# A two-layer transformer trunk with spatial gating, attention and feed-forward blocks

A Trainium2 kernel in raw Bass, and a series of changes to it. Each change is traced through the code, then its result is given.

Each engine runs its own instruction stream inside one block, and hand-counted semaphores order every exchange between them. The SP queue streams weight quarters into `w_raw`, and each of these weights and each activation that it multiplies is used as a high and a low part, so that TensorE accumulates the three products high-high, high-low and low-high in the banks of `ps`. Between sublayers TensorE transposes `x_sb` into the banks listed in `X_BANK`, and the evacuation scales the tiles by the gain column in `gpre` and splits them into `act_hi` and `act_lo`. At the start, `first_ticks` interleaves these transposes with the first products while VectorE and ScalarE evacuate in `first_fill`. GpSimd builds the identity matrix and raises the means to the power -0.5 for the normalisations.

## The inputs

The reference program's inputs, by name, type and shape:

~~~text
x: float32 [1, 256, 2048]
norm_pre_mix: float32 [2, 2048]
norm_post_mix: float32 [2, 2048]
norm_pre_ffn: float32 [2, 2048]
norm_post_ffn: float32 [2, 2048]
ab_w_in: float32 [1, 2048, 5120]
sgu_ln_g: float32 [1, 1024]
sgu_ln_b: float32 [1, 1024]
sgu_w: float32 [1, 8, 128, 128]
sgu_b: float32 [1, 8, 128]
ab_w_out: float32 [1, 2048, 2048]
sb_w_in: float32 [1, 2048, 6144]
sb_w_out: float32 [1, 2048, 2048]
ffn_w1: float32 [2, 2048, 8192]
ffn_w2: float32 [2, 8192, 2048]
~~~

## The kernel

This version passes the check below. Parts that the changes do not touch are left out, as marked.

~~~python
from contextlib import ExitStack
import numpy as np
import concourse.bass as bass
from concourse import mybir
F32 = mybir.dt.float32
F32R = mybir.dt.float32r
ALU = mybir.AluOpType
ACT = mybir.ActivationFunctionType
AX = mybir.AxisListType
P = 128
T = 256
TB = T // P
D = 2048
KT = D // P
NC = 512
TICKS = KT // 2
QUARTERS = 4
RING = 4
A_W = D // 2
GROUPS = A_W // P
LAYERS = 2
POWERS_TO_X = (1, 5, 8, 11)
X_BANK = (6, 7, 4, 5, 2, 3, 6, 7)
DFF = 4 * D
FGROUPS = DFF // D
HG = 4
L0_HEADS = 8
L1_GROUPS = 4
SCALE = float(P) ** -0.5
RMS_EPS = 1e-6
LN_EPS = 1e-5
TRI = 3 * P
FAR = 1e30
ROW_HALVES = [(b, slice(h * D // 2, (h + 1) * D // 2)) for b in range(TB) for h in range(2)]
X_PARTS = 4
U_IN0, U_OUT0, U_FFN0, U_IN1, U_OUT1, U_FFN1, UNITS = 0, 10, 14, 46, 58, 62, 94
OUT_ORDER = ([(u, s) for u in range(3) for s in range(6)] + [(u, s) for u in range(3) for s in (6, 7)]
             + [(3, s) for s in range(8)])
OUT_BUF = [0, 1, 2, 0]
OUT_POST = {20: 0, 22: 1, 24: 2}
GATE, GATE_HI, GATE_LO = (5, 7, 10, 12), (6, 9, 11, 13), (6, 9, 11, 13)
MIX = (1, 2, 8, 9)
TURNS_GATE = {9: 3, 11: 2, 13: 3, 14: 4, 15: 4}
TURNS_L0 = {11: 4, 12: 4, 13: 4, 14: 4}
TURNS_L1 = {9: 2, 10: 2, 11: 4, 12: 2, 13: 4, 14: 2}
TURNS_K = {17: 4, 18: 4, 19: 4, 20: 4}
def shape_constants():
    p = np.arange(P)[:, None]
    j = np.arange(P)[None, :]
    dist = np.concatenate([p - j, p + P - j, p - j], axis=1)
    causal = dist >= 0
# ... lines 52 to 56 left out
    suffix = np.where(p >= j, -1.0, 0.0)
    return np.concatenate([suffix, -np.ones((P, P)), far, count, mask], axis=1).astype(np.float32)
def trunk_kernel(nc, x_in, pre_mix, post_mix, pre_ffn, post_ffn, ab_w_in, ln_g, ln_b, sgu_w, sgu_b,
                 ab_w_out, sb_w_in, sb_w_out, ffn_w1, ffn_w2, shapes, out):
    ctx = ExitStack()
    with ctx:
        def sb(name, shape, dt=F32):
            return ctx.enter_context(nc.sbuf_tensor(name, shape, dt))
        def sem(name):
            return ctx.enter_context(nc.semaphore(name))
# ... lines 67 to 92 left out
        bna = sb("bna", [P, TB, 2])
        mx = sb("mx", [P, 2, HG])
        den = sb("den", [P, 2, HG])
        rden = sb("rden", [P, 2, HG])
        ps = ctx.enter_context(nc.psum_tensor("ps", [P, 8, 512], F32))
        ident = cst[:, 0:P]
        far_c, count_c, mask_c = (cst[:, 3 * P + i * TRI:3 * P + (i + 1) * TRI] for i in range(3))
        act_hi, act_lo = act_pair[:, :, 0, :], act_pair[:, :, 1, :]
        va_n = y_sb[:, 0, :].rearrange("p (b c) -> p b c", b=TB)
        uT = y_sb[:, 1, :].rearrange("p (f t) -> p f t", t=T)
        sgu_nat = v_sb[:, :, :].rearrange("p b (g j) -> p (b g) j", j=P)
        sgu_bb = v_sb[:, :, :].rearrange("p b (g j) -> p (b g) j", j=P)
        sgu_wT = zs[:, :, :].rearrange("p h c -> p (h c)")[:, 0:GROUPS * P].rearrange("p (g i) -> p g i", i=P)
        gain_rows = tmp[0:4 * KT, HG - 1, 0:P]
        q_flat, k_flat = (t[:, :, :].rearrange("p h t -> p (h t)").rearrange("p (b n) -> p b n", b=TB)
                          for t in (qT, kT))
        relu_tok, sq_tok, sq_T = q_flat, k_flat, qT
        q_tok, k_tok = k_flat, y_sb[:, 0, 0:T * HG].rearrange("p (b n) -> p b n", b=TB)
        junk = tmp[:, 0:HG, :].rearrange("p h c -> p (h c)")
        junk_x = zs[:, 0:HG, :].rearrange("p h c -> p (h c)")
        gated = [junk[:, i * 512:(i + 1) * 512].rearrange("p (g t) -> p g t", t=T) for i in (1, 2)]
        lng_b, lnb_b = gpost[:, 0:A_W], gpost[:, A_W:D]
        def bank2(b):
            return ps[:, 2 * b:2 * b + 2, :]
        s_x = [sem(f"s_x{i}") for i in range(8)]
        s_zero = sem("s_zero")
        s_id = sem("s_id")
        s_cst = sem("s_cst")
        s_row0 = sem("s_row0")
        s_rows = sem("s_rows")
        s_sguw = sem("s_sguw")
        s_sgub = sem("s_sgub")
        s_bias = sem("s_bias")
        raw_landed = [sem(f"raw_landed{i}") for i in range(QUARTERS)]
        s_kt = [sem(f"s_kt{i}") for i in range(3)]
        s_even = {t: sem(f"s_even{t}") for t in (2, 4, 6)}
        s_kt_hi = sem("s_kt_hi")
        s_kt_lo = sem("s_kt_lo")
        s_gp = sem("s_gp")
        s_out = sem("s_out")
# ... lines 133 to 139 left out
        s_half = sem("s_half")
        s_warm = sem("s_warm")
        s_mean = sem("s_mean")
        s_pow = sem("s_pow")
        s_prepT = sem("s_prepT")
        s_prep = sem("s_prep")
        s_ssx = sem("s_ssx")
        s_ssy = sem("s_ssy")
        s_yg = sem("s_yg")
        s_ysum = sem("s_ysum")
        s_yl = sem("s_yl")
        s_xupd = sem("s_xupd")
        s_dve = sem("s_dve")
        s_tr = sem("s_tr")
        s_tr0 = sem("s_tr0")
        s_ehi0 = sem("s_ehi0")
        s_elo0 = sem("s_elo0")
        s_ehi = sem("s_ehi")
        s_elo = sem("s_elo")
        s_y0 = sem("s_y0")
        f_relu, f_sq, f_turned, f_hi, f_half = (sem(n) for n in ("f_relu", "f_sq", "f_turned", "f_hi", "f_half"))
        s_ln = sem("s_ln")
        s_mix, s_sgt, s_gate, s_ghi, s_glo = (sem(n) for n in ("s_mix", "s_sgt", "s_gate", "s_ghi", "s_glo"))
        s_turned = sem("s_turned")
        s_sc = sem("s_sc")
        s_zs = sem("s_zs")
        s_sm = sem("s_sm")
        s_ex = sem("s_ex")
        s_pn = sem("s_pn")
        s_pT = sem("s_pT")
        s_pc = sem("s_pc")
        s_ab = sem("s_ab")
        s_sp = sem("s_sp")
        s_sums = sem("s_sums")
        s_sphi = sem("s_sphi")
        s_splo = sem("s_splo")
        s_S = sem("s_S")
        s_e = sem("s_e")
        s_a = sem("s_a")
        s_o = sem("s_o")
        s_ohi = sem("s_ohi")
        s_olo = sem("s_olo")
        block = ctx.enter_context(nc.Block())
        @block.sync
        def _(sp):
            def load_quarter(u, q, w, k0, col):
                if not (isinstance(u, int) and u == 0):
                    sp.wait_ge(lo_ready, 8 * u + (2 * q - 6))
                src = w[bass.ds(k0 + 4 * P * q, 4 * P), bass.ds(col, NC)].rearrange("(k p) n -> p k n", p=P)
                sp.dma_start(w_raw[:, q, :, :], src).then_inc(raw_landed[q], 16)
            def load_unit(u, w, k0, col):
                for q in range(QUARTERS):
                    load_quarter(u, q, w, k0, col)
# ... lines 193 to 201 left out
            def load_gain(gain, layer, free_after):
                sp.wait_ge(post_done, free_after)
                sp.dma_start(gpost[:, :], gain[layer:layer + 1, :].partition_broadcast(P)
                             ).then_inc(s_gp, 16)
            def load_ffn(u0, layer):
                w1, w2 = ffn_w1[layer], ffn_w2[layer]
                with sp.Fori(0, FGROUPS - 1) as g:
                    with sp.Fori(0, 4) as j:
                        load_unit(u0 + 8 * g + j, w1, 0, (4 * g + j) * NC)
                    with sp.Fori(0, 4) as j:
                        load_unit(u0 + 8 * g + 4 + j, w2, g * D, j * NC)
                load_gain(post_ffn, layer, u0 + 1)
                g = FGROUPS - 1
                with sp.Fori(0, 4) as j:
                    load_unit(u0 + 8 * g + j, w1, 0, (4 * g + j) * NC)
                with sp.Fori(0, 4) as j:
                    load_unit(u0 + 8 * g + 4 + j, w2, g * D, j * NC)
            def load_x(i):
                cols = slice(i * D // 8, (i + 1) * D // 8)
                sp.dma_start(x_sb[:, :, cols], x_in[0][:, cols].rearrange("(b p) d -> p b d", p=P)
                             ).then_inc(s_x[i], 16)
            def load_first(kt, signal):
                sp.dma_start(w_raw[:, 0, kt, :], ab_w_in[0][P * kt:P * (kt + 1), 2 * NC:3 * NC]).then_inc(signal, 16)
            def load_tick(t, signal):
                src, at = ab_w_in[0][2 * P * t:2 * P * (t + 1), 2 * NC:3 * NC], 2 * (t % 2)
                sp.dma_start(w_raw[:, t // 2, at:at + 2, :], src.rearrange("(k p) n -> p k n", p=P)
                             ).then_inc(signal, 16)
            load_x(0)
            load_first(0, s_kt[0])
            load_first(1, s_kt[1])
            load_x(1)
            load_first(2, s_kt[2])
            load_first(3, raw_landed[0])
            for t in range(2, TICKS):
                load_x(t)
                load_tick(t, raw_landed[t // 2] if t % 2 else s_even[t])
            sp.dma_start(sgu_nat, sgu_w[0].rearrange("g i j -> i g j")).then_inc(s_sguw, 16)
            sp.dma_start(lng_b, ln_g[0:1, :].partition_broadcast(P)).then_inc(s_sgub, 16)
            sp.dma_start(lnb_b, ln_b[0:1, :].partition_broadcast(P)).then_inc(s_sgub, 16)
            load_unit(1, ab_w_in[0], 0, 3 * NC)
            sp.dma_start(cst[:, P:], shapes[:, :]).then_inc(s_cst, 16)
            for u, c in ((2, 0), (3, 1)):
                load_unit(u, ab_w_in[0], 0, c * NC)
            sp.wait_ge(s_prepT, 4)
            sp.dma_start(v_sb[:, :, :].rearrange("p b n -> p (b n)"),
                         sgu_b[0:1].rearrange("o g i -> o (g i)").partition_broadcast(P)).then_inc(s_bias, 16)
            with sp.Fori(0, 2) as g:
                for i in range(3):
                    load_unit(4 + 3 * g + i, ab_w_in[0], 0, (4 + 2 * i + g) * NC)
            load_gain(post_mix, 0, 5)
            load_out(U_OUT0, ab_w_out[0])
            load_ffn(U_FFN0, 0)
            with sp.Fori(0, L1_GROUPS) as g:
                for i in range(3):
                    load_unit(U_IN1 + 3 * g + i, sb_w_in[0], 0, (4 * i + g) * NC)
            load_gain(post_mix, 1, U_IN1)
            load_out(U_OUT1, sb_w_out[0])
            load_ffn(U_FFN1, 1)
            def store(b, first, end, done):
                sp.wait_ge(s_xupd, 2 * X_PARTS * 3 + done)
                cols = slice(first * D // (2 * X_PARTS), end * D // (2 * X_PARTS))
                sp.dma_start(out[0, b * P:(b + 1) * P, cols], x_sb[:, b, cols]).then_inc(s_out, 16)
            stores = ((0, 0, 4, 2), (0, 4, 8, 4), (1, 0, 4, 6), (1, 4, 6, 7), (1, 6, 7, 8), (1, 7, 8, 9))
            for b, first, end, done in stores:
                store(b, first, end, done)
            sp.wait_ge(s_out, 16 * len(stores))
        @block.gpsimd
        def _(pool):
            nc.gpsimd.memset(rs_bc[:, :], 0.0).then_inc(s_warm, 1)
            nc.gpsimd.memset(neg_half[:, :], -0.5).then_inc(s_half, 1)
            nc.gpsimd.memset(ident, 0.0).then_inc(s_zero, 1)
            pool.wait_ge(s_zero, 1)
            nc.gpsimd.affine_select(out=ident, in_=ident, compare_op=ALU.not_equal, fill=1.0, base=0,
                                    pattern=[[-1, P]], channel_multiplier=1).then_inc(s_id, 1)
            pool.wait_ge(s_half, 1)
            done = 0
            def power(cols):
                nonlocal done
                done += 1
                pool.wait_ge(s_mean, done)
                nc.gpsimd.tensor_tensor(rst[:, cols], rst[:, cols], neg_half[:, 0:cols.stop - cols.start], ALU.pow
                                        ).then_inc(s_pow, 1)
            rs_y0, rs_y1, rs_x, rs_ln = slice(2, 3), slice(3, 4), slice(6, 8), slice(8, 10)
            power(rs_x)
            pool.wait_ge(s_sguw, 16)
            nc.gpsimd.affine_select(out=sgu_nat, in_=sgu_nat, compare_op=ALU.is_ge, fill=0.0, base=0,
                                    pattern=[[0, GROUPS], [-1, P]], channel_multiplier=1).then_inc(s_tril, 1)
            power(rs_ln)
            for layer in range(LAYERS):
                for cols in (rs_y0, rs_y1, rs_x):
                    power(cols)
                pool.wait_ge(s_xupd, 2 * X_PARTS * (2 * layer + 1))
                nc.gpsimd.memset(y_sb[:, :, :], 0.0).then_inc(s_y0, 1)
                for cols in (rs_y0, rs_y1, rs_x) if layer == 0 else (rs_y0, rs_y1):
                    power(cols)
        @block.scalar
        def _(act):
# ... lines 299 to 308 left out
            def conv_at(u, t):
                if t < 4:
                    conv(u, t + 4)
                elif not (isinstance(u, int) and u == UNITS - 1):
                    conv(u + 1, t - 4)
            def unit(u, post, extras=None, first=1):
                for t in range(first, TICKS):
                    for f in (extras or {}).get(t, []):
# ... lines 317 to 323 left out
            def unit_finished(u):
                act.wait_ge(pe_ticks, 8 * u + 8)
            def nothing():
                pass
            def split_pair(k, j, part):
                for i in range(2):
                    kt = 2 * j + i
                    last = nc.scalar.activation(act_hi[:, kt, part], ps[:, X_BANK[j], i * T + part.start:i * T + part.stop],
                                                ACT.Copy, scale=gpre[:, k * KT + kt:k * KT + kt + 1])
                return last
            def split_block0(k, part):
                act.wait_ge(s_tr0, 2 * k - 1 + part)
                for j in ((0, 1), (2,))[part]:
                    last = split_pair(k, j, slice(0, P))
                last.then_inc(s_ehi0, 1)
            def evacuate(k, j):
                act.wait_ge(s_tr, 8 * k + j + 1)
                part = slice(P, T) if k and j < 3 else slice(0, T)
                split_pair(k, j, part).then_inc(s_ehi, 1)
            def fill(k, u):
                for j in range(8):
# ... lines 345 to 349 left out
            def first_fill():
                def first_kt(kt, landed, done):
                    act.wait_ge(landed, 16)
                    nc.scalar.activation(w_hi[:, kt // 2, kt % 2, :], w_raw[:, 0, kt, :], ACT.Copy).then_inc(done, 1)
                first_kt(0, s_kt[0], s_kt_hi)
                first_kt(1, s_kt[1], hi_ready)
                first_kt(2, s_kt[2], s_kt_hi)
                act.wait_ge(s_prep, 1)
                act.wait_ge(s_ehi, 1)
                evacuate(0, 1)
                first_kt(3, raw_landed[0], hi_ready)
                for j in (2, 3):
                    evacuate(0, j)
                    conv(0, j)
                for j, half in ((4, 0), (5, 2), (6, 1), (7, 3)):
                    conv(0, j)
                    evacuate(0, j)
                    squares_x_half(0, half)
            squares = [0, 0]
            def junk_free():
                for semaphore, n in zip((s_ssx, s_ssy), squares):
                    if n:
                        act.wait_ge(semaphore, n)
            def squares_x_half(k, i):
# ... lines 374 to 376 left out
                else:
                    for semaphore in (s_x[4:8] if i % 2 else s_x[0:4]):
                        act.wait_ge(semaphore, 16)
                junk_free()
# ... lines 381 to 388 left out
            def transition(k, u, source, ready):
                ready(0)
                square_y(source[0], 3, 0)
                if k < 4:
                    conv(u, 0)
                    conv(u, 1)
                    split_block0(k, 0)
                if k == 2:
                    conv(u, 2)
                ready(1)
                square_y(source[1], 3, 1)
                if k < 4:
                    if k != 2:
                        conv(u, 2)
                    split_block0(k, 1)
                    fill(k, u)
            def l0_exp(grp):
                act.wait_ge(s_sm, 4 * grp + 4)
                nc.scalar.activation(zs[:, :, :], zs[:, :, :], ACT.Exp).then_inc(s_ex, 1)
            def l0_copy_pT(n):
                act.wait_ge(s_pT, n + 1)
                b = 2 * (n % 2)
                nc.scalar.activation(tmp[:, b:b + 2, :], ps[:, 4 + b:6 + b, 0:TRI], ACT.Copy).then_inc(s_pc, 1)
            def o_hi(n, b, tile):
                act.wait_ge(s_o, n + 1)
                nc.scalar.activation(hid_hi[:, bass.ds(tile, 2), :],
                                     ps[:, 6 + b, :].rearrange("p (h t) -> p h t", t=T), ACT.Copy).then_inc(s_ohi, 1)
            def l0_extras(grp):
                return {3: [lambda: l0_exp(grp)], 8: [lambda: l0_copy_pT(2 * grp), lambda: l0_copy_pT(2 * grp + 1)],
                        10: [lambda: o_hi(2 * grp, 0, 8 + 4 * grp), lambda: o_hi(2 * grp + 1, 1, 8 + 4 * grp + 2)]}
# ... lines 419 to 427 left out
            def l1_soft_hi(b, grp):
                act.wait_ge(s_sp, 2 * grp + (b + 1))
                if b == 1:
                    act.wait_ge(s_S, 2 * grp + 1)
                nc.scalar.activation(soft_hi[:, :, :], tmp[:, 2 * b:2 * b + 2, :], ACT.Copy).then_inc(s_sphi, 1)
            def l1_weights(b, grp):
                z = zs[:, 2 * b:2 * b + 2, :]
                act.wait_ge(s_e, 2 * grp + (b + 1))
                nc.scalar.activation(z, z, ACT.Exp).then_inc(s_a, 1)
# ... lines 437 to 441 left out
            def qkv_group(u, extras):
                for i in range(3):
                    unit(u + i, nothing, {t - 8 * i: f for t, f in extras.items() if 8 * i < t <= 8 * i + 8})
# ... lines 445 to 463 left out
            def ffn(u0, layer):
# ... lines 465 to 482 left out
                def group_up(g):
                    for j in range(4):
                        unit(u0 + 8 * g + j, lambda: squares_of(g, j), {3: [lambda: split_hi(g, j - 1)]} if j else None)
# ... lines 486 to 494 left out
                group_up(FGROUPS - 1)
                total = [junk[:, b * NC:(b + 1) * NC] for b in range(TB)]
                u = u0 + 8 * (FGROUPS - 1) + 4
                def ready(b, j=3):
                    act.wait_ge(s_ysum, 8 * layer + 2 * j + b + 1)
                for j in range(3):
                    def post(j=j):
                        for b in range(TB):
                            ready(b, j)
                            square_y(total[b], j, b)
                    unit(u + j, post, {3: [lambda: split_hi(FGROUPS - 1, 3)]} if j == 0 else None)
                for t in range(1, 4):
                    conv_at(u + 3, t)
                transition(2 * layer + 2, u + 4, total, ready)
            def load_gain_rows(i, g, l, signal):
                act.dma_start(tmp[i * KT:(i + 1) * KT, HG - 1, 0:P], g[l].rearrange("(k p) -> k p", p=P)
                              ).then_inc(signal, 16)
            load_gain_rows(0, pre_mix, 0, s_row0)
            act.wait_ge(s_half, 1)
            nc.scalar.activation(warm[:, :], neg_half[:, :], ACT.Gelu)
            act.wait_ge(s_prepT, 1)
            nc.scalar.activation(gpre[:, 0:KT], ps[:, 0, 0:KT], ACT.Copy).then_inc(s_prep, 1)
            first_fill()
            for i, (g, l) in enumerate(((pre_ffn, 0), (pre_mix, 1), (pre_ffn, 1))):
                load_gain_rows(i + 1, g, l, s_rows)
            def gelu_v(j):
                unit_finished(j)
                act.wait_ge(s_pow, 1)
                for b in range(TB):
                    last = nc.scalar.activation(va_n[:, b, j * NC:(j + 1) * NC], ps[:, 2 * j + b, :], ACT.Gelu,
                                                scale=rst[:, 6 + b:7 + b])
                last.then_inc(act_post, 1)
            def gelu_u(j):
# ... lines 528 to 532 left out
            def gate_hi(m):
                act.wait_ge(s_gate, m + 1)
                nc.scalar.activation(hid_hi[:, 2 * m:2 * m + 2, :],
                                     gated[m % 2], ACT.Copy).then_inc(s_ghi, 1)
            def small_parts():
                act.wait_ge(s_prepT, 2)
                nc.scalar.activation(gpre[:, KT:4 * KT], ps[:, 5, KT:4 * KT], ACT.Copy).then_inc(s_prep, 1)
                act.wait_ge(s_prepT, 4)
                act.wait_ge(s_ssx, 4)
# ... lines 542 to 551 left out
            def suffix_matrices():
                act.wait_ge(s_cst, 16)
                nc.scalar.activation(sum_mats[:, :], cst[:, P:3 * P], ACT.Copy).then_inc(s_sums, 1)
# ... lines 555 to 560 left out
        def _(dve):
            steps, powers = [0], [0]
            def chain(ins):
                steps[0] += 1
                ins.then_inc(s_dve, 1)
                dve.wait_ge(s_dve, steps[0])
# ... lines 567 to 571 left out
            def conv_at(u, t):
                if t < 4:
                    conv(u, t + 4)
                elif not (isinstance(u, int) and u == UNITS - 1):
                    conv(u + 1, t - 4)
            def unit(u, post, extras=None, first=1):
                for t in range(first, TICKS):
                    for f in (extras or {}).get(t, []):
# ... lines 580 to 582 left out
                for f in (extras or {}).get(TICKS, []):
                    f()
                if not (isinstance(u, int) and u == UNITS - 1):
                    conv(u + 1, 4)
            def unit_finished(u):
                dve.wait_ge(pe_ticks, 8 * u + 8)
            def rsqrt(dst, src, scale, eps):
                nc.vector.tensor_scalar(dst, src, scale, eps, ALU.mult, ALU.add).then_inc(s_mean, 1)
                powers[0] += 1
                dve.wait_ge(s_pow, powers[0])
            def raise_power(ins):
                ins.then_inc(s_mean, 1)
                powers[0] += 1
                return powers[0]
            def update_x(k, b, power, parts):
                dve.wait_ge(s_pow, power)
                dve.wait_ge(s_yl, 2 * k - 1 + b)
                for i in parts:
                    update_cols(b, slice(i * D // X_PARTS, (i + 1) * D // X_PARTS))
            def update_cols(b, cols):
                nc.vector.scalar_tensor_tensor(x_sb[:, b, cols], y_sb[:, b, cols], rst[:, 2 + b:3 + b],
                                               x_sb[:, b, cols], ALU.mult, ALU.add).then_inc(s_xupd, 1)
            def split_pair(k, j, part):
                for i in range(2):
                    kt = 2 * j + i
                    last = nc.vector.scalar_tensor_tensor(
                        act_lo[:, kt, part], ps[:, X_BANK[j], i * T + part.start:i * T + part.stop],
                        gpre[:, k * KT + kt:k * KT + kt + 1], act_hi[:, kt, part].bitcast(F32), ALU.mult, ALU.subtract)
                return last
            def split_block0(k):
                dve.wait_ge(s_ehi0, 2 * k - 1)
                split_pair(k, 0, slice(0, P)).then_inc(s_elo0, 1)
            def evacuate(k, j):
                dve.wait_ge(s_ehi, 8 * k + j + 1)
                part = slice(P, T) if k and j == 0 else slice(0, T)
                split_pair(k, j, part).then_inc(s_elo, 1)
            def fill(k, u):
                for j in range(1, 8):
                    if 2 <= j < 5:
                        conv(u, j)
                    evacuate(k, j)
                    if j == 5:
                        mean_x(k)
            def first_fill():
                def first_kt(kt, converted, n, done):
                    dve.wait_ge(converted, n)
                    nc.vector.tensor_tensor(w_lo[:, kt // 2, kt % 2, :], w_raw[:, 0, kt, :],
                                            w_hi[:, kt // 2, kt % 2, :].bitcast(F32), ALU.subtract).then_inc(done, 1)
                first_kt(0, s_kt_hi, 1, s_kt_lo)
                evacuate(0, 0)
                first_kt(1, hi_ready, 1, lo_ready)
                first_kt(2, s_kt_hi, 2, s_kt_lo)
                evacuate(0, 1)
                first_kt(3, hi_ready, 2, lo_ready)
                for j in (2, 3):
                    evacuate(0, j)
                    conv(0, j)
                for j in range(4, TICKS):
                    conv(0, j)
                    evacuate(0, j)
# ... lines 643 to 666 left out
            def transition(k, u, take):
                dve.wait_ge(s_ssy, 8 * (k - 1) + 6)
                chain(nc.vector.tensor_reduce(rst[:, 0:2], ssy[:, :, 0:3], AX.X, ALU.add))
                chain(nc.vector.tensor_scalar(rst[:, 0:2], rst[:, 0:2], 1.0 / D, RMS_EPS, ALU.mult, ALU.add))
                def mean_y(b):
                    dve.wait_ge(s_ssy, 8 * (k - 1) + 7 + b)
                    return raise_power(nc.vector.tensor_scalar(rst[:, 2 + b:3 + b], ssy[:, b, 3:4], 1.0 / D,
                                                               rst[:, b:b + 1], ALU.mult, ALU.add))
                take(0, 0)
                power = mean_y(0)
                take(0, 1)
                held = X_PARTS if k in (1, 3) else X_PARTS - 1
                update_x(k, 0, power, range(held))
                if k < 4:
                    conv(u, 0)
                if k in (1, 3):
                    split_block0(k)
                take(1, 0)
                update_x(k, 0, power, range(held, X_PARTS))
                power = mean_y(1)
                take(1, 1)
                if k == 2:
                    split_block0(k)
                dve.sem_inc(post_done, 1)
                if k == 4:
                    update_x(k, 1, power, range(X_PARTS - 1))
                    for half in range(2):
                        update_cols(1, slice(D - (2 - half) * D // 8, D - (1 - half) * D // 8))
                    return
                update_x(k, 1, power, range(3))
                evacuate(k, 0)
                conv(u, 1)
                update_x(k, 1, power, range(3, X_PARTS))
                fill(k, u)
# ... lines 701 to 705 left out
            def halves(t):
                return t[:, :, 0:P], t[:, :, P:TRI]
            def l0_max(grp):
                dve.wait_ge(s_zs, 4 * grp + 4)
                for i, z in enumerate(halves(zs)):
                    nc.vector.tensor_reduce(mx[:, i, :], z, AX.X, ALU.max).then_inc(s_sm, 1)
# ... lines 712 to 716 left out
            def l0_count(grp):
                dve.wait_ge(s_ex, grp + 1)
                chain(nc.vector.tensor_tensor(zs[:, :, :], zs[:, :, :],
                                              count_c.unsqueeze(1).broadcast_to([P, HG, TRI]), ALU.mult))
# ... lines 721 to 727 left out
            def o_lo(n, b, tile):
                dve.wait_ge(s_ohi, n + 1)
                nc.vector.tensor_tensor(hid_lo[:, bass.ds(tile, 2), :], ps[:, 6 + b, :].rearrange("p (h t) -> p h t", t=T),
                                        hid_hi[:, bass.ds(tile, 2), :].bitcast(F32), ALU.subtract).then_inc(s_olo, 1)
            def l0_extras(grp):
                return {1: [lambda: l0_max(grp)], 2: [lambda: l0_less_max(grp)], 4: [lambda: l0_count(grp)],
                        5: [lambda: l0_normalise(grp)],
                        10: [lambda: o_lo(2 * grp, 0, 8 + 4 * grp), lambda: o_lo(2 * grp + 1, 1, 8 + 4 * grp + 2)]}
            def l1_scores(h, grp):
                dve.wait_ge(s_sc, 4 * grp + (L0_HEADS + h + 1))
                nc.vector.tensor_tensor(zs[:, h, :], ps[:, 4 + h, 0:TRI], mask_c, ALU.add).then_inc(s_zs, 1)
# ... lines 739 to 756 left out
            def qkv_group(u, extras, q_plan, scores):
                def scaled(i, dst, factor=None):
                    unit_finished(u + i)
                    for b in range(TB):
# ... lines 761 to 799 left out
            def ffn(u0, layer):
                f0 = 16 * layer
                def turn_squares(g, j):
                    dve.wait_ge(f_sq, f0 + 4 * g + (j + 1))
                    turn(sq_T, sq_tok, range(0, 6))
# ... lines 805 to 813 left out
                def group_up(g):
                    for j in range(4):
                        unit(u0 + 8 * g + j, lambda: turn_squares(g, j), turned(g, j - 1) if j else None)
# ... lines 817 to 822 left out
                def group_down(g):
                    for j in range(4):
                        unit(u0 + 8 * g + 4 + j, lambda: add_y(g, j), turned(g, 3) if j == 0 else None)
# ... lines 826 to 841 left out
                def gained(j, b):
                    dve.wait_ge(s_gp, 16 * k)
                    cols = slice(j * NC, (j + 1) * NC)
                    return nc.vector.tensor_tensor(y_sb[:, b, cols], total[b], gpost[:, cols], ALU.mult)
                for j in range(3):
                    def post(j=j):
# ... lines 848 to 852 left out
                        gained(j, 1).then_inc(post_done, 1)
                    unit(u3 + j, post, turned(FGROUPS - 1, 3) if j == 0 else None)
                for t in range(1, 4):
                    conv_at(u3 + 3, t)
                def take(b, step):
                    if step == 0:
                        if b == 0:
                            dve.wait_ge(s_block0, k)
                            dve.wait_ge(post_done, u3 + 3)
                        else:
                            unit_finished(u3 + 3)
                        complete(3, b)
                    else:
                        gained(3, b).then_inc(s_yl, 1)
                        dve.wait_ge(s_yl, 2 * k - 1 + b)
                transition(k, u3 + 4, take)
            dve.wait_ge(s_prep, 1)
            dve.wait_ge(s_tr, 1)
            for i in range(2):
                last = nc.vector.tensor_scalar(act_hi[:, i, :], ps[:, X_BANK[0], i * T:(i + 1) * T], gpre[:, i:i + 1], None,
                                               ALU.mult)
            last.then_inc(s_ehi, 1)
            first_fill()
            def stats_v(j):
                dve.wait_ge(act_post, j + 1)
                for b in range(TB):
                    last = nc.vector.bn_stats(bn[:, b, j, :], va_n[:, b, j * NC:(j + 1) * NC])
                last.then_inc(post_done, 1)
            def layernorm_v(step):
                if step == 0:
                    dve.wait_ge(post_done, 2)
                    for b in range(TB):
                        chain(nc.vector.bn_aggr(bna[:, b, :], bn[:, b, :, :]))
                    rsqrt(rst[:, 8:10], bna[:, :, 1], 1.0, LN_EPS)
                    for b in range(TB):
                        nc.vector.tensor_scalar(va_n[:, b, :], va_n[:, b, :], bna[:, b, 0:1], rst[:, 8 + b:9 + b],
                                                ALU.subtract, ALU.mult).then_inc(s_ln, 1)
                else:
                    dve.wait_ge(s_ln, step + 1)
                    dve.wait_ge(s_sgub, 32)
                    g = (lng_b if step == 1 else lnb_b).unsqueeze(1).broadcast_to([P, TB, A_W])
                    nc.vector.tensor_tensor(va_n, va_n, g, ALU.mult if step == 1 else ALU.add).then_inc(s_ln, 1)
            def turn_u(j):
                dve.wait_ge(act_post, 3 + j)
            def turns_u(j):
                dst, src = uT[:, 4 * j:4 * j + 4, :], (q_flat, k_flat)[j]
                plan = turns({t: 4 for t in range(1, 5)}, dst, src)
                return {**plan, 4: [lambda: turn(dst, src, range(12, 16)).then_inc(post_done, 1)]}
            mixed = junk[:, 0:512].rearrange("p (g c i) -> p g c i", g=2, i=P)
            def gate(m):
# ... lines 903 to 935 left out
        def _(pe):
            def mm(dst, lhsT, rhs, start, stop):
                return nc.tensor.matmul(dst, lhsT, rhs, start=start, stop=stop, skip_group_check=True)
# ... lines 939 to 949 left out
            def closing_ticks(buf, u, k):
                for b in range(TB):
                    for s in range(4, TICKS):
                        if b == 0:
                            pe.wait_ge(lo_ready, 8 * u + s + 1)
                        if b == 1 and s == 7 and k < 4:
                            pe.wait_ge(s_xupd, 2 * X_PARTS * (k - 1) + 1)
                            for j in range(2):
                                last = transpose_pair(j, 0)
                            last.then_inc(s_tr0, 1)
                        for i in range(2):
                            kt = 2 * s + i
                            dst, tok, slot = ps[:, 2 * buf + b, :], slice(b * P, (b + 1) * P), s % RING
                            mm(dst, hid_hi[:, kt, tok], w_hi[:, slot, i, :], False, False)
                            mm(dst, hid_hi[:, kt, tok], w_lo[:, slot, i, :], False, False)
                            last = mm(dst, hid_lo[:, kt, tok], w_hi[:, slot, i, :], False, kt == KT - 1)
                        if b == 1:
                            last.then_inc(pe_ticks, 1)
                    if b == 0:
                        last.then_inc(s_block0, 1)
            def first_ticks():
                def products(s, i, act, w):
                    for b in range(TB):
                        last = mm(ps[:, b, :], act[:, 2 * s + i, b * P:(b + 1) * P], w[:, s, i, :],
                                  s == 0 and i == 0 and act is act_hi and w is w_hi, False)
                    return last
                def first_pair(j):
                    pe.wait_ge(s_x[j], 16)
                    for b in range(TB):
                        last = transpose_pair(j, b)
                    last.then_inc(s_tr, 1)
                first_pair(0)
                warm_up(2, P)
                pe.wait_ge(s_ehi, 1)
                pe.wait_ge(s_kt_hi, 1)
                products(0, 0, act_hi, w_hi)
                pe.wait_ge(s_kt_lo, 1)
                products(0, 0, act_hi, w_lo)
                pe.wait_ge(s_elo, 1)
                products(0, 0, act_lo, w_hi)
                first_pair(1)
                pe.wait_ge(hi_ready, 1)
                products(0, 1, act_hi, w_hi)
                products(0, 1, act_lo, w_hi)
                pe.wait_ge(lo_ready, 1)
                products(0, 1, act_hi, w_lo).then_inc(pe_ticks, 1)
                pe.wait_ge(s_kt_hi, 2)
                pe.wait_ge(s_ehi, 2)
                products(1, 0, act_hi, w_hi)
                pe.wait_ge(s_kt_lo, 2)
                products(1, 0, act_hi, w_lo)
                late_transposes(0, 1)
                pe.wait_ge(hi_ready, 2)
                products(1, 1, act_hi, w_hi)
                pe.wait_ge(s_elo, 2)
                for i in range(2):
                    products(1, i, act_lo, w_hi)
                late_transposes(0, 2)
                pe.wait_ge(lo_ready, 2)
                products(1, 1, act_hi, w_lo).then_inc(pe_ticks, 1)
                pe.wait_ge(hi_ready, 3)
                pe.wait_ge(s_ehi, 3)
                for i in range(2):
                    products(2, i, act_hi, w_hi)
                pe.wait_ge(s_elo, 3)
                for i in range(2):
                    products(2, i, act_lo, w_hi)
                pe.wait_ge(lo_ready, 3)
                for i in range(2):
                    last = products(2, i, act_hi, w_lo)
                last.then_inc(pe_ticks, 1)
            def opening_ticks(k, u, buf):
                for s in range(2):
                    pe.wait_ge(hi_ready, 8 * u + s + 1)
                    pe.wait_ge(s_ehi, 8 * k + s + 1)
                    for i in range(2):
                        mm(ps[:, 2 * buf + 1, :], act_hi[:, 2 * s + i, P:T], w_hi[:, s, i, :], s == 0 and i == 0, False)
# ... lines 1027 to 1041 left out
                last.then_inc(pe_ticks, 1)
            def unit(u, buf, hi=act_hi, lo=act_lo, fresh=None, extras=None, before=None, closing=None):
                need = u if fresh is not None else u - 1
                if not (isinstance(need, int) and need <= 0):
# ... lines 1046 to 1062 left out
            def transpose_pair(j, b):
                for i in range(2):
                    kt = 2 * j + i
                    last = nc.tensor.transpose(ps[:, X_BANK[j], i * T + b * P:i * T + (b + 1) * P],
                                               x_sb[:, b, kt * P:(kt + 1) * P], ident)
                return last
            def transposes(k, u):
                def updated(b, j):
                    pe.wait_ge(s_xupd, 2 * X_PARTS * (k - 1) + X_PARTS * b + j // 2 + 1)
                def keep_busy(bank, n):
                    for _ in range(n):
                        mm(ps[:, bank, :], hid_hi[:, 0, 0:P], hid_hi[:, 0:2, :], True, True)
                def block0_hi(s):
                    for i in range(2):
                        mm(ps[:, 0, :], act_hi[:, 2 * s + i, 0:P], w_hi[:, s, i, :], s == 0 and i == 0, False)
# ... lines 1078 to 1097 left out
                for j in (0, 1):
                    transpose_pair(j, 1).then_inc(s_tr, 1)
                pe.wait_ge(hi_ready, 8 * u + 3)
                pe.wait_ge(s_ehi0, 2 * k)
                block0_hi(2)
                updated(1, 2)
                for j in (2, 3):
                    transpose_pair(j, 1).then_inc(s_tr, 1)
            def block0_lo(w, act, ready, value):
                pe.wait_ge(ready, value)
                for i in range(2):
                    mm(ps[:, 0, :], act[:, i, 0:P], w[:, 0, i, :], False, False)
            def late_transposes(k, s):
                if k == 0:
                    pairs = (s + 1,) if s < 7 else ()
                    if pairs:
                        pe.wait_ge(s_x[s + 1], 16)
                else:
                    pairs = {1: (4, 5, 6), 2: (7,)}.get(s, ())
                    if s == 1:
                        pe.wait_ge(s_xupd, 2 * X_PARTS * k)
                for j in pairs:
                    if j >= 6:
                        pe.wait_ge(s_elo, 8 * k + j - 5)
                    if k == 0 or j >= 6:
                        transpose_pair(j, 0)
                    transpose_pair(j, 1).then_inc(s_tr, 1)
            def l0_scores(grp):
                pe.wait_ge(s_turned, grp + 1)
# ... lines 1127 to 1150 left out
            def l0_extras(grp):
                return {0: [lambda: l0_scores(grp)], 8: [lambda: l0_pT(grp)], 10: [lambda: l0_values(grp)]}
# ... lines 1153 to 1177 left out
            def l1_extras(grp):
                return {0: [lambda: l1_scores(grp)], 8: [lambda: l1_suffix(0, grp)], 12: [lambda: l1_suffix(1, grp)],
                        15: [lambda: l1_values(grp)]}
            def qkv_group(u, extras, fresh=None):
                for i in range(3):
                    unit(u + i, (u + i) % 2, fresh=fresh if i == 0 else None,
# ... lines 1184 to 1200 left out
                def up(g, first=0):
                    for j in range(first, 4):
                        unit(u0 + 8 * g + j, j % 2)
# ... lines 1204 to 1222 left out
            def warm_up(n, width):
                for _ in range(n):
                    mm(ps[:, 1, 0:width], rs_bc[:, 0:P], rs_bc[:, 0:width], True, True)
            pe.wait_ge(s_warm, 1)
            warm_up(3, T)
            pe.wait_ge(s_id, 1)
            pe.wait_ge(s_row0, 16)
            nc.tensor.transpose(ps[:, 0, 0:KT], gain_rows[0:KT], ident[0:KT, 0:KT]).then_inc(s_prepT, 1)
            def small_parts():
                pe.wait_ge(s_rows, 48)
                nc.tensor.transpose(ps[:, 5, 0:4 * KT], gain_rows, ident[0:4 * KT, 0:4 * KT]).then_inc(s_prepT, 1)
                pe.wait_ge(s_tril, 1)
                for g in range(GROUPS):
# ... lines 1236 to 1270 left out
_INS = ['x', 'norm_pre_mix', 'norm_post_mix', 'norm_pre_ffn', 'norm_post_ffn', 'ab_w_in', 'sgu_ln_g', 'sgu_ln_b',
        'sgu_w', 'sgu_b', 'ab_w_out', 'sb_w_in', 'sb_w_out', 'ffn_w1', 'ffn_w2']
_OUT = ((1, T, D), 'float32')
def kernel(**inputs):
# ... lines 1275 to 1283 left out
    for name, a in arrays.items():
        args.append(nc.dram_tensor(name, a.shape, _mybir.dt.from_np(a.dtype), kind="ExternalInput").ap())
    args.append(nc.dram_tensor("out_dram", _OUT[0], _mybir.dt.from_np(_np.dtype(_OUT[1])), kind="ExternalOutput").ap())
# ... lines 1287 to 1290 left out
~~~

## The check

Each version is built for the chip and then run in the instruction-level simulator with its race detector on. The run must end, and the outputs must be finite and agree with the reference within bounds. A version can fail by a data race (a PSUM bank conflict among them), a semaphore race, a deadlock, NaN or inf, wrong values, a read of memory that it has not written, or a refusal by the build. The simulator fills memory that was never written with NaN and refuses most reads of bytes that still belong to an earlier tile.

## Change 1, to the kernel above

~~~diff
--- before.py
+++ after.py
@@ -152,6 +152,8 @@
         s_dve = sem("s_dve")
         s_tr = sem("s_tr")
         s_tr0 = sem("s_tr0")
+        s_tr_first = sem("s_tr_first")
+        s_ehi_first = sem("s_ehi_first")
         s_ehi0 = sem("s_ehi0")
         s_elo0 = sem("s_elo0")
         s_ehi = sem("s_ehi")
@@ -227,7 +229,6 @@
                 sp.dma_start(w_raw[:, t // 2, at:at + 2, :], src.rearrange("(k p) n -> p k n", p=P)
                              ).then_inc(signal, 16)
             load_x(0)
-            load_first(0, s_kt[0])
             load_first(1, s_kt[1])
             load_x(1)
             load_first(2, s_kt[2])
@@ -267,6 +268,7 @@
             sp.wait_ge(s_out, 16 * len(stores))
         @block.gpsimd
         def _(pool):
+            pool.dma_start(tmp[0:KT, HG - 1, 0:P], pre_mix[0].rearrange("(k p) -> k p", p=P)).then_inc(s_row0, 16)
             nc.gpsimd.memset(rs_bc[:, :], 0.0).then_inc(s_warm, 1)
             nc.gpsimd.memset(neg_half[:, :], -0.5).then_inc(s_half, 1)
             nc.gpsimd.memset(ident, 0.0).then_inc(s_zero, 1)
@@ -509,7 +511,7 @@
             def load_gain_rows(i, g, l, signal):
                 act.dma_start(tmp[i * KT:(i + 1) * KT, HG - 1, 0:P], g[l].rearrange("(k p) -> k p", p=P)
                               ).then_inc(signal, 16)
-            load_gain_rows(0, pre_mix, 0, s_row0)
+            act.dma_start(w_raw[:, 0, 0, :], ab_w_in[0][0:P, 2 * NC:3 * NC]).then_inc(s_kt[0], 16)
             act.wait_ge(s_half, 1)
             nc.scalar.activation(warm[:, :], neg_half[:, :], ACT.Gelu)
             act.wait_ge(s_prepT, 1)
@@ -867,11 +869,11 @@
                         dve.wait_ge(s_yl, 2 * k - 1 + b)
                 transition(k, u3 + 4, take)
             dve.wait_ge(s_prep, 1)
-            dve.wait_ge(s_tr, 1)
             for i in range(2):
+                dve.wait_ge((s_tr_first, s_tr)[i], 1)
                 last = nc.vector.tensor_scalar(act_hi[:, i, :], ps[:, X_BANK[0], i * T:(i + 1) * T], gpre[:, i:i + 1], None,
                                                ALU.mult)
-            last.then_inc(s_ehi, 1)
+                last.then_inc((s_ehi_first, s_ehi)[i], 1)
             first_fill()
             def stats_v(j):
                 dve.wait_ge(act_post, j + 1)
@@ -978,15 +980,21 @@
                     for b in range(TB):
                         last = transpose_pair(j, b)
                     last.then_inc(s_tr, 1)
-                first_pair(0)
+                pe.wait_ge(s_x[0], 16)
+                for i in range(2):
+                    for b in range(TB):
+                        last = nc.tensor.transpose(ps[:, X_BANK[0], i * T + b * P:i * T + (b + 1) * P],
+                                                   x_sb[:, b, i * P:(i + 1) * P], ident)
+                    last.then_inc((s_tr_first, s_tr)[i], 1)
                 warm_up(2, P)
-                pe.wait_ge(s_ehi, 1)
+                pe.wait_ge(s_ehi_first, 1)
                 pe.wait_ge(s_kt_hi, 1)
                 products(0, 0, act_hi, w_hi)
                 pe.wait_ge(s_kt_lo, 1)
                 products(0, 0, act_hi, w_lo)
                 pe.wait_ge(s_elo, 1)
                 products(0, 0, act_lo, w_hi)
+                pe.wait_ge(s_ehi, 1)
                 first_pair(1)
                 pe.wait_ge(hi_ready, 1)
                 products(0, 1, act_hi, w_hi)
~~~

The first pair of transposes signals each half separately, `s_tr_first` then `s_tr`, and two startup loads move to the Pool and Activation queues. Two things are to be checked: whether `first_ticks` and the `tensor_scalar` loop never access the bank `X_BANK[0]` of `ps` at the same time, and whether every reader of `act_hi[:, 1, :]` is ordered after `s_ehi` reaches 1.

`X_BANK[0]` is 6. In `first_ticks` the two i = 0 transposes write columns 0 to 255 of that bank and raise `s_tr_first`; the two i = 1 transposes then write columns 256 to 511 and raise `s_tr`. These 512 fp32 columns are one 2 KiB bank on all 128 partitions.

On VectorE, pass 0 of the loop has waited for `s_prep` and for `s_tr_first` at 1, then reads columns 0 to 255 of bank 6. Neither wait covers the i = 1 transposes, and TensorE issues them with no wait in between, so its write and the VectorE read can meet in bank 6. Disjoint columns do not help: the Trainium skill's page "PSUM — Partial Sum Buffer" states that two engines on one bank and quadrant collide whatever the address, and that the hardware does not arbitrate.

`act_hi[:, 1, :]` is written by pass 1, which raises `s_ehi`. `products(0, 1, act_hi, w_hi)` follows the added `pe.wait_ge(s_ehi, 1)`, and `evacuate(0, 0)` waits for the same count. That order holds, but bank 6 is raced.

Verdict: it fails with a data race.

Result: the version failed with a data race.

~~~text
PsumBankConflict: PSUM bank conflict (core 0): DVE READ(ps) and the earlier PE WRITE(ps) both use PSUM bank 6, partitions 0-31, and nothing orders them: the earlier instruction is PE instruction #8 and engine DVE is only synchronized with PE instructions through #6. Two engines may not access one 2048-byte PSUM bank within the same 32-partition quadrant at the same time, reads included and whether or not their bytes overlap (here partitions 0-127 on PE and 0-127 on DVE): the bank is one single-ported RAM per partition and the hardware does not arbitrate. On trn2 the NEFF runs to completion and NRT reports TRAINIUM_NC_ERROR_TYPE_PSUM_COLLISION (NRT_EXEC_COMPLETED_WITH_ERR, code 1004), a colliding read can return corrupted data and a colliding Activation or DVE write is mostly dropped; measured for every pairing of a PE write, an Activation read or write and a DVE read or write in one block, clean across quadrants and across banks. Order the two with a semaphore wait, or put them on different banks. (neuron-cc's scheduler fences such pairs, in a pass concourse does not run; Tile serializes the accesses to each PSUM bank.)
[cut]
~~~

## Change 2, to the kernel above

~~~diff
--- before.py
+++ after.py
@@ -152,6 +152,8 @@
         s_dve = sem("s_dve")
         s_tr = sem("s_tr")
         s_tr0 = sem("s_tr0")
+        s_tr_first = sem("s_tr_first")
+        s_ehi_first = sem("s_ehi_first")
         s_ehi0 = sem("s_ehi0")
         s_elo0 = sem("s_elo0")
         s_ehi = sem("s_ehi")
@@ -227,7 +229,6 @@
                 sp.dma_start(w_raw[:, t // 2, at:at + 2, :], src.rearrange("(k p) n -> p k n", p=P)
                              ).then_inc(signal, 16)
             load_x(0)
-            load_first(0, s_kt[0])
             load_first(1, s_kt[1])
             load_x(1)
             load_first(2, s_kt[2])
@@ -267,6 +268,7 @@
             sp.wait_ge(s_out, 16 * len(stores))
         @block.gpsimd
         def _(pool):
+            pool.dma_start(tmp[0:KT, HG - 1, 0:P], pre_mix[0].rearrange("(k p) -> k p", p=P)).then_inc(s_row0, 16)
             nc.gpsimd.memset(rs_bc[:, :], 0.0).then_inc(s_warm, 1)
             nc.gpsimd.memset(neg_half[:, :], -0.5).then_inc(s_half, 1)
             nc.gpsimd.memset(ident, 0.0).then_inc(s_zero, 1)
@@ -509,7 +511,7 @@
             def load_gain_rows(i, g, l, signal):
                 act.dma_start(tmp[i * KT:(i + 1) * KT, HG - 1, 0:P], g[l].rearrange("(k p) -> k p", p=P)
                               ).then_inc(signal, 16)
-            load_gain_rows(0, pre_mix, 0, s_row0)
+            act.dma_start(w_raw[:, 0, 0, :], ab_w_in[0][0:P, 2 * NC:3 * NC]).then_inc(s_kt[0], 16)
             act.wait_ge(s_half, 1)
             nc.scalar.activation(warm[:, :], neg_half[:, :], ACT.Gelu)
             act.wait_ge(s_prepT, 1)
@@ -867,11 +869,11 @@
                         dve.wait_ge(s_yl, 2 * k - 1 + b)
                 transition(k, u3 + 4, take)
             dve.wait_ge(s_prep, 1)
-            dve.wait_ge(s_tr, 1)
             for i in range(2):
+                dve.wait_ge((s_tr_first, s_tr)[i], 1)
                 last = nc.vector.tensor_scalar(act_hi[:, i, :], ps[:, X_BANK[0], i * T:(i + 1) * T], gpre[:, i:i + 1], None,
                                                ALU.mult)
-            last.then_inc(s_ehi, 1)
+                last.then_inc((s_ehi_first, s_ehi)[i], 1)
             first_fill()
             def stats_v(j):
                 dve.wait_ge(act_post, j + 1)
@@ -978,15 +980,21 @@
                     for b in range(TB):
                         last = transpose_pair(j, b)
                     last.then_inc(s_tr, 1)
-                first_pair(0)
+                pe.wait_ge(s_x[0], 16)
+                for i in range(2):
+                    for b in range(TB):
+                        last = nc.tensor.transpose(ps[:, X_BANK[i], i * T + b * P:i * T + (b + 1) * P],
+                                                   x_sb[:, b, i * P:(i + 1) * P], ident)
+                    last.then_inc((s_tr_first, s_tr)[i], 1)
                 warm_up(2, P)
-                pe.wait_ge(s_ehi, 1)
+                pe.wait_ge(s_ehi_first, 1)
                 pe.wait_ge(s_kt_hi, 1)
                 products(0, 0, act_hi, w_hi)
                 pe.wait_ge(s_kt_lo, 1)
                 products(0, 0, act_hi, w_lo)
                 pe.wait_ge(s_elo, 1)
                 products(0, 0, act_lo, w_hi)
+                pe.wait_ge(s_ehi, 1)
                 first_pair(1)
                 pe.wait_ge(hi_ready, 1)
                 products(0, 1, act_hi, w_hi)
~~~

The first two column tiles of `x_sb` are transposed into banks `X_BANK[0]` and `X_BANK[1]` with separate signals, and two startup loads change queue. Two things are to be checked: whether the `tensor_scalar` loop and `split_pair(0, 0, ...)` read the bank of `ps` that each transpose wrote, and whether `first_pair(1)` writes bank `X_BANK[1]` only after its earlier contents have been used.

The transposes now write `ps[:, X_BANK[i], ...]` at columns `i * T + b * P`. For i = 0 that is bank 6, columns 0 to 255; for i = 1 it is bank 7, columns 256 to 511. The `tensor_scalar` loop still reads `ps[:, X_BANK[0], i * T:(i + 1) * T]`. Pass 0 reads bank 6, columns 0 to 255, which are filled. Pass 1 waits for `s_tr` and then reads bank 6, columns 256 to 511.

The TensorE work in front of that point goes elsewhere: `warm_up` writes bank 1 and the gain transpose writes `ps[:, 0, 0:KT]`. So pass 1 reads columns that this kernel has not written. `split_pair(0, 0, ...)` uses `X_BANK[j]` with j = 0 for both halves and would read the same columns later; pass 1 comes first.

`first_pair(1)` fills all of bank 7. It stands behind `pe.wait_ge(s_elo, 1)` and `pe.wait_ge(s_ehi, 1)`, so it races with neither Vector step, but the tile it overwrites there was never consumed. The read of unwritten PSUM decides.

Verdict: it reads memory that it has not written, or goes out of bounds.

Result: the version read memory that it had not written, or went out of bounds.

~~~text
RuntimeError: Attempt to read data for psum tensor ps (id: 1) accessed memory that's uninitialized
~~~

## Change 3, to the kernel above

~~~diff
--- before.py
+++ after.py
@@ -509,7 +509,7 @@
             def load_gain_rows(i, g, l, signal):
                 act.dma_start(tmp[i * KT:(i + 1) * KT, HG - 1, 0:P], g[l].rearrange("(k p) -> k p", p=P)
                               ).then_inc(signal, 16)
-            load_gain_rows(0, pre_mix, 0, s_row0)
+            act.dma_start(w_raw[:, 0, 0, :], ab_w_in[0][0:P, 2 * NC:3 * NC]).then_inc(s_kt[0], 16)
             act.wait_ge(s_half, 1)
             nc.scalar.activation(warm[:, :], neg_half[:, :], ACT.Gelu)
             act.wait_ge(s_prepT, 1)
~~~

On the Activation queue, the load of the first gain rows is replaced by a load of the first weight tile into `w_raw[:, 0, 0, :]`. Two things are to be checked: whether `s_kt[0]` at 16 shows that all of `w_raw[:, 0, 0, :]` has landed and is not written again, and whether `s_row0` reaches 16 with `gain_rows[0:KT]` filled.

`w_raw[:, 0, 0, :]` has two writers at the start. The new Activation-queue DMA copies `ab_w_in[0][0:P, 2 * NC:3 * NC]` into it and adds 16 to `s_kt[0]`. On the SP queue `load_first(0, s_kt[0])` still follows `load_x(0)`; with kt = 0 it writes the same bytes and also adds 16. Neither waits for the other: the first stands before `act.wait_ge(s_half, 1)`, the second follows only another load.

By the Trainium skill's page "DMA: Bandwidth & Descriptors", nothing but a waited completion semaphore orders two DMAs of which one is on the SP queue and the other on the Activation queue, and two in flight on one semaphore can fill each other's count. A count of 16 can be engines 0 to 7 of both, with partitions 64 to 127 not landed when `first_kt(0, s_kt[0], s_kt_hi)` reads. The two writes race.

The deleted `load_gain_rows(0, pre_mix, 0, s_row0)` filled `gain_rows[0:KT]` and raised `s_row0`; the later calls use `s_rows` and rows from 16 up. `pe.wait_ge(s_row0, 16)` has lost that producer, a second fault. The race comes first, because both DMAs go out at the start without needing TensorE.

Verdict: it fails with a data race.

Result: the version failed with a data race.

~~~text
RaceCondition: Single-core race (core 0)
WRITE(w_raw) without proper synchronization with prior op WRITE(w_raw) that updates s_kt0 to 16, but this WRITE only waited on s_kt0 >= 0. Both are SDMA packets (numbered per (queue, engine) ring, over the whole run, in the order their producers registered them): prior is packets on HWDGE queue of Activation (qActDynamicHW) engines 0,1,2,3,4,5,6,7,8,9,10,11,12,13,14,15 (#0 on engine 0); current is packets on HWDGE queue of SP (qSPDynamicHW) engines 0,1,2,3,4,5,6,7,8,9,10,11,12,13,14,15 (#1 on engine 0): different DMA queues, and nothing but a waited semaphore orders packets across queues. Reme [cut]
[cut]
~~~

## Change 4, to the kernel above

~~~diff
--- before.py
+++ after.py
@@ -152,6 +152,8 @@
         s_dve = sem("s_dve")
         s_tr = sem("s_tr")
         s_tr0 = sem("s_tr0")
+        s_tr_first = sem("s_tr_first")
+        s_ehi_first = sem("s_ehi_first")
         s_ehi0 = sem("s_ehi0")
         s_elo0 = sem("s_elo0")
         s_ehi = sem("s_ehi")
@@ -227,7 +229,6 @@
                 sp.dma_start(w_raw[:, t // 2, at:at + 2, :], src.rearrange("(k p) n -> p k n", p=P)
                              ).then_inc(signal, 16)
             load_x(0)
-            load_first(0, s_kt[0])
             load_first(1, s_kt[1])
             load_x(1)
             load_first(2, s_kt[2])
@@ -267,6 +268,7 @@
             sp.wait_ge(s_out, 16 * len(stores))
         @block.gpsimd
         def _(pool):
+            pool.dma_start(tmp[0:KT, HG - 1, 0:P], pre_mix[0].rearrange("(k p) -> k p", p=P)).then_inc(s_row0, 16)
             nc.gpsimd.memset(rs_bc[:, :], 0.0).then_inc(s_warm, 1)
             nc.gpsimd.memset(neg_half[:, :], -0.5).then_inc(s_half, 1)
             nc.gpsimd.memset(ident, 0.0).then_inc(s_zero, 1)
@@ -509,7 +511,7 @@
             def load_gain_rows(i, g, l, signal):
                 act.dma_start(tmp[i * KT:(i + 1) * KT, HG - 1, 0:P], g[l].rearrange("(k p) -> k p", p=P)
                               ).then_inc(signal, 16)
-            load_gain_rows(0, pre_mix, 0, s_row0)
+            act.dma_start(w_raw[:, 0, 0, :], ab_w_in[0][0:P, 2 * NC:3 * NC]).then_inc(s_kt[0], 16)
             act.wait_ge(s_half, 1)
             nc.scalar.activation(warm[:, :], neg_half[:, :], ACT.Gelu)
             act.wait_ge(s_prepT, 1)
@@ -606,7 +608,7 @@
                 for i in range(2):
                     kt = 2 * j + i
                     last = nc.vector.scalar_tensor_tensor(
-                        act_lo[:, kt, part], ps[:, X_BANK[j], i * T + part.start:i * T + part.stop],
+                        act_lo[:, kt, part], ps[:, X_BANK[i if k == 0 and j == 0 else j], i * T + part.start:i * T + part.stop],
                         gpre[:, k * KT + kt:k * KT + kt + 1], act_hi[:, kt, part].bitcast(F32), ALU.mult, ALU.subtract)
                 return last
             def split_block0(k):
@@ -867,11 +869,11 @@
                         dve.wait_ge(s_yl, 2 * k - 1 + b)
                 transition(k, u3 + 4, take)
             dve.wait_ge(s_prep, 1)
-            dve.wait_ge(s_tr, 1)
             for i in range(2):
-                last = nc.vector.tensor_scalar(act_hi[:, i, :], ps[:, X_BANK[0], i * T:(i + 1) * T], gpre[:, i:i + 1], None,
+                dve.wait_ge((s_tr_first, s_tr)[i], 1)
+                last = nc.vector.tensor_scalar(act_hi[:, i, :], ps[:, X_BANK[i], i * T:(i + 1) * T], gpre[:, i:i + 1], None,
                                                ALU.mult)
-            last.then_inc(s_ehi, 1)
+                last.then_inc((s_ehi_first, s_ehi)[i], 1)
             first_fill()
             def stats_v(j):
                 dve.wait_ge(act_post, j + 1)
@@ -978,9 +980,14 @@
                     for b in range(TB):
                         last = transpose_pair(j, b)
                     last.then_inc(s_tr, 1)
-                first_pair(0)
+                pe.wait_ge(s_x[0], 16)
+                for i in range(2):
+                    for b in range(TB):
+                        last = nc.tensor.transpose(ps[:, X_BANK[i], i * T + b * P:i * T + (b + 1) * P],
+                                                   x_sb[:, b, i * P:(i + 1) * P], ident)
+                    last.then_inc((s_tr_first, s_tr)[i], 1)
                 warm_up(2, P)
-                pe.wait_ge(s_ehi, 1)
+                pe.wait_ge(s_ehi_first, 1)
                 pe.wait_ge(s_kt_hi, 1)
                 products(0, 0, act_hi, w_hi)
                 pe.wait_ge(s_kt_lo, 1)
~~~

The first two transposed tiles get separate banks and signals, their two Vector readers index `X_BANK` to match, and two startup loads change queue. Two things are to be checked: whether `first_pair(1)` writes bank `X_BANK[1]` only after both Vector reads of it finish, and whether `products(0, 1, act_hi, w_hi)` is ordered after the write of `act_hi[:, 1, :]`.

Tile 0 goes to bank 6 and tile 1 to bank 7, and both Vector steps read `X_BANK[i]`, so each reads the bank that was written. While `tensor_scalar` pass 0 reads bank 6 after `s_tr_first`, TensorE writes bank 7; pass 1 waits for `s_tr`. Until `first_pair(1)`, bank 7 has two readers: pass 1, which raises `s_ehi` to 1, and the i = 1 instruction of `split_pair(0, 0, ...)`, the `last` that raises `s_elo` to 1. `evacuate(0, 0)` waits for `s_ehi` at 1 before that split. TensorE passes `pe.wait_ge(s_elo, 1)` before `first_pair(1)`, so both reads have finished.

Pass 1 is also the writer of `act_hi[:, 1, :]`. The same chain, `s_ehi` into VectorE and `s_elo` into TensorE, stands ahead of `products(0, 1, act_hi, w_hi)`. The earlier `products(0, 0, act_hi, w_hi)` reads only tile 0, which `s_ehi_first` covers.

Each moved load remains single: SP's `load_first(0, s_kt[0])` is deleted where the Activation DMA appears, and the Pool DMA brings `s_row0` to 16 in place of `load_gain_rows(0, pre_mix, 0, s_row0)`.

Verdict: it passes the check.

Result: the version passed the check.
